# A change to a kernel

A Trainium2 kernel in Tile. Each change is traced through the code before it is run; then its result is given, and at the end why.

## The inputs

From the reference program:

~~~python
D_MODEL = 1024
BATCH = 1
SEQ = 512
DEPTH = 2
DA_HEADS = 4
DA_QK_DIM = 64
DA_V_DIM = 2 * DA_QK_DIM
RET_HEADS = 4
RET_QK_DIM = 64
RET_V_DIM = 64
RET_CHUNK = 128
SC_WIDTH = 256
SC_GROUPS = 4
CONV_W = 3
D_FF = 2816
REL_BUCKETS = 32
REL_MAX_DIST = 128
ROPE_THETA = 10000.0
Q_BLOCK = 128
EPS = 1e-6
N_BRANCH = 3
DA_QK_W = DA_HEADS * 2 * DA_QK_DIM
DA_V_W = DA_HEADS * DA_V_DIM
RET_QK_W = RET_HEADS * RET_QK_DIM
RET_V_W = RET_HEADS * RET_V_DIM
IN_SPLITS = (DA_QK_W, DA_QK_W, DA_V_W,
             RET_QK_W, RET_QK_W, RET_V_W, RET_V_W,
             SC_WIDTH, SC_WIDTH, SC_WIDTH,
             N_BRANCH * D_MODEL)
IN_WIDTH = 2 * DA_QK_W + DA_V_W + 2 * RET_QK_W + 2 * RET_V_W + 3 * SC_WIDTH + N_BRANCH * D_MODEL
kernel_name = "hybrid_gated_diffattn_retention_shortconv"
_drawn_inputs = setup_inputs
def setup_inputs(seed: int = 0) -> dict:
    key = jax.random.key(seed)
    ks = jax.random.split(key, 24)
    f32 = jnp.float32
    nrm = lambda k, shape, s: jax.random.normal(k, shape, f32) * s
    gain = lambda k, shape: 1.0 + 0.05 * jax.random.normal(k, shape, f32)
    return {
        "x": nrm(ks[0], (BATCH, SEQ, D_MODEL), 1.0),
        "rel_bias": nrm(ks[1], (REL_BUCKETS, DA_HEADS), 0.5),
        "norm_mix_g": gain(ks[2], (DEPTH, D_MODEL)),
        "w_in": nrm(ks[3], (DEPTH, D_MODEL, IN_WIDTH), D_MODEL ** -0.5),
        "b_gate": nrm(ks[4], (DEPTH, N_BRANCH * D_MODEL), 0.02),
        "da_q_norm_g": gain(ks[5], (DEPTH, DA_QK_DIM)),
        "da_k_norm_g": gain(ks[6], (DEPTH, DA_QK_DIM)),
        "da_lambda": nrm(ks[7], (DEPTH, 4, DA_QK_DIM), 0.1),
        "da_subln_g": gain(ks[8], (DEPTH, DA_V_DIM)),
        "ret_norm_g": gain(ks[9], (DEPTH, RET_V_DIM)),
        "sc_conv_w": nrm(ks[10], (DEPTH, CONV_W, SC_WIDTH), CONV_W ** -0.5),
        "sc_conv_b": nrm(ks[11], (DEPTH, SC_WIDTH), 0.02),
        "w_branch_da": nrm(ks[12], (DEPTH, DA_V_W, D_MODEL), DA_V_W ** -0.5),
        "w_branch_ret": nrm(ks[13], (DEPTH, RET_V_W, D_MODEL), RET_V_W ** -0.5),
        "w_branch_sc": nrm(ks[14], (DEPTH, SC_WIDTH, D_MODEL), SC_WIDTH ** -0.5),
        "w_out": nrm(ks[15], (DEPTH, D_MODEL, D_MODEL), 0.5 * D_MODEL ** -0.5),
        "norm_ffn_g": gain(ks[16], (DEPTH, D_MODEL)),
        "w_ffn_in": nrm(ks[17], (DEPTH, D_MODEL, 2 * D_FF), D_MODEL ** -0.5),
        "ffn_conv_w": nrm(ks[18], (DEPTH, CONV_W, D_FF), CONV_W ** -0.5),
        "ffn_conv_b": nrm(ks[19], (DEPTH, D_FF), 0.02),
        "w_ffn_out": nrm(ks[20], (DEPTH, D_FF, D_MODEL), 0.5 * D_FF ** -0.5),
    }
def setup_inputs(seed=0):
    import zlib
    import numpy as np
    out = dict(_drawn_inputs(seed))
    spreads = {}
    factors = {'b_gate': 8.0,
     'da_q_norm_g': 3.538,
     'da_k_norm_g': 3.935,
     'da_subln_g': 3.94,
     'ret_norm_g': 4.405,
     'sc_conv_b': 7.136,
     'ffn_conv_b': 7.273}
    for name, (base, spread) in spreads.items():
        noise = np.random.default_rng([zlib.crc32(name.encode()), seed]).standard_normal(out[name].shape)
        drawn = base * np.exp(spread * noise) if base else spread * noise
        out[name] = __import__('jax').numpy.asarray(drawn.astype(out[name].dtype))
    for name, factor in factors.items():
        out[name] = (out[name] * factor).astype(out[name].dtype)
    return out
~~~

## The kernel

This version passes the check below.

~~~python
import math
from contextlib import ExitStack
import numpy as np
import concourse.bass as bass
import concourse.tile as tile
from concourse import mybir
from concourse.masks import make_identity
from concourse._compat import with_exitstack
F32 = mybir.dt.float32
F32R = mybir.dt.float32r
I32 = mybir.dt.int32
AF = mybir.ActivationFunctionType
ALU = mybir.AluOpType
AX = mybir.AxisListType
PSUM = bass.MemoryType.PSUM
DRAM = bass.MemoryType.DRAM
P = 128
D = 1024
S = 512
DEPTH = 2
KT = D // P
ST = S // P
H = 4
DFF = 2816
FT = DFF // P
GROUPS = (8, 7, 7)
BUCKETS = 32
MAX_DIST = 128
EPS = 1e-6
BIG = 1.0e30
NTU = 30
STATS = 2
SOME = 5
COVER = 3.9
DONE = object()
HL = 3
G_MIX, G_FFN, B_GATE, G_Q, G_K, G_SUB, G_RET = 0, 8, 16, 40, 41, 42, 43
SC_W, SC_B, FF_W, FF_B, NPAR = 44, 50, 52, 118, 140
@with_exitstack
def trunk(ctx, tc, xT, wr, wh, wt, wda, wret, wsc, wo, wf, w2, par, lamp, relb, onehot, mask, rope, gtab, out):
    nc = tc.nc
    V, A, G, T = nc.vector, nc.scalar, nc.gpsimd, nc.tensor
    cp = ctx.enter_context(tc.tile_pool(name="cp", bufs=1))
    wp = ctx.enter_context(tc.tile_pool(name="wp", bufs=3))
    tp = ctx.enter_context(tc.tile_pool(name="tp", bufs=1))
    sp = ctx.enter_context(tc.tile_pool(name="sp", bufs=4))
    pm = ctx.enter_context(tc.tile_pool(name="pm", bufs=4, space=PSUM))
    pa = ctx.enter_context(tc.tile_pool(name="pa", bufs=4, space=PSUM))
    dr = ctx.enter_context(tc.tile_pool(name="dr", bufs=1, space=DRAM))
    def temp(name, w=S):
        return tp.tile([P, w], F32, tag="s", name=name, bufs=7, padded_shape=[P, S])
    def gslot(name):
        return tp.tile([P, S], F32, tag="g", name=name, bufs=10)
    def pairN(name):
        return tp.tile([P, 2, S], F32R, tag="N", name=name, bufs=10)
    def pairA(name, w=S):
        return tp.tile([P, 2, w], F32R, tag="aT", name=name, bufs=2, padded_shape=[P, 2, S])
    def wide(name, dt=F32R):
        return tp.tile([P, ST, 256], dt, tag="N", name=name, bufs=10)
    def run(steps):
        for _ in steps:
            pass
    def weave(first, second):
        due = 0.0
        for _ in first:
            due += COVER
            while due > 0.0:
                cost = next(second, None)
                if cost is None:
                    break
                due -= cost
        run(second)
    def staggered(tasks):
        t = 0
        while tasks:
            live = []
            for start, task in tasks:
                if start <= t and next(task, DONE) is DONE:
                    continue
                live.append((start, task))
            tasks = live
            t += 1
            yield
    def small(n, name):
        return sp.tile([P, n], F32, tag=f"s{n}", name=name, bufs=8)
    def main(name):
        return pm.tile([P, S], F32, tag="main", name=name)
    def aux(name):
        return pa.tile([P, S], F32, tag="aux", name=name)
    def weights(src, name):
        n = src.shape[1]
        with tc.high_priority():
            raw = wp.tile([P, n], F32, tag="raw", bufs=2, name="raw_" + name, padded_shape=[P, D])
            nc.sync.dma_start(raw, src)
            tag, bufs = ("", HL) if 2 * n > D else ("b", 2)
            hi, lo = [
                wp.tile([P, n], F32R, tag=t + tag, name=f"{t}_{name}", padded_shape=[P, D if n > D // 2 else D // 2], bufs=bufs)
                for t in ("hi", "lo")
            ]
            A.copy(hi, raw)
            V.tensor_tensor(lo, raw, hi.bitcast(F32), ALU.subtract)
        return hi, lo
    def mm3(o, a, b, start, stop):
        T.matmul(o, a[0], b[0], start=start, stop=False)
        T.matmul(o, a[0], b[1], start=False, stop=False)
        T.matmul(o, a[1], b[0], start=False, stop=stop)
    def split(src, hi, lo, g=None):
        if g is None:
            A.copy(hi, src)
            V.tensor_tensor(lo, src, hi.bitcast(F32), ALU.subtract)
        else:
            A.activation(hi, src, AF.Copy, scale=g)
            V.scalar_tensor_tensor(lo, src, g, hi.bitcast(F32), ALU.mult, ALU.subtract)
        return hi, lo
    def split2(src, t, g=None):
        n = src.shape[-1]
        return split(src, t[:, 0, :n], t[:, 1, :n], g)
    ident = cp.tile([P, P], F32, name="ident")
    make_identity(nc, ident)
    ones = cp.tile([P, P], F32, name="ones")
    G.memset(ones, 1.0)
    warm = cp.tile([P, 1], F32, name="warm")
    A.activation(warm, ones[:, 0:1], AF.Tanh)
    pars = []
    for l in range(DEPTH):
        p_ = cp.tile([P, NPAR], F32, name=f"par{l}")
        with tc.high_priority():
            nc.sync.dma_start(p_, par[l])
        pars.append(p_)
    x = [cp.tile([P, S], F32, name=f"x{k}") for k in range(KT)]
    def load_x(k):
        with tc.high_priority():
            nc.sync.dma_start(x[k], xT[:, k])
    rope_t = cp.tile([P, 2, ST, 64], F32, name="rope_t")
    gtab_t = cp.tile([P, ST, 8], F32, name="gtab_t")
    mask_t = cp.tile([P, P], F32, name="mask_t")
    bias_t = cp.tile([P, H, S], F32, name="bias_t")
    def constants():
        nc.sync.dma_start(gtab_t, gtab)
        nc.sync.dma_start(rope_t, rope)
        nc.sync.dma_start(mask_t, mask)
    def biases():
        rb = cp.tile([BUCKETS + 1, H], F32, name="rb")
        V.memset(rb[BUCKETS : BUCKETS + 1], -BIG)
        G.dma_start(rb[:BUCKETS], relb)
        line = dr.tile([H, 640], F32, name="line")
        for a, b in ((0, 512), (512, 640)):
            oh = temp(f"oh{a}", b - a)[: BUCKETS + 1]
            G.dma_start(oh, onehot[:, a:b])
            ps = aux(f"psb{a}")
            T.matmul(ps[:H, : b - a], rb, oh, start=True, stop=True)
            row = temp(f"line{a}", b - a)[:H]
            V.tensor_copy(row, ps[:H, : b - a])
            G.dma_start(line[:, a:b], row)
        skew = dr.tile([H, P * 640], F32, name="skew")
        G.dma_start(skew.rearrange("h (p n) -> h p n", n=640), line.unsqueeze(1).broadcast_to([H, P, 640]))
        src = skew[:, 127 : 127 + 639 * P].rearrange("h (p n) -> p h n", n=639)
        G.dma_start(bias_t, src[:, :, :S])
    pads = [cp.tile([P, S + 2], F32, name=f"pad{i}") for i in range(2)]
    for t in pads:
        G.memset(t[:, 0:2], 0.0)
    state = cp.tile([P, 2, ST - 1, P], F32R, name="state")
    G.memset(state.bitcast(F32), 0.0)
    qz = [cp.tile([P, ST, 2, P], F32R, name=f"qz{a}") for a in range(2)]
    for t in qz:
        G.memset(t.bitcast(F32), 0.0)
    def rsqrt(f, v, n, name):
        t = sp.tile([P, n], F32, tag=f"nt{n}", name=f"nt{name}", bufs=2)
        V.tensor_scalar(t.bitcast(I32), v.bitcast(I32), 1, None, ALU.logical_shift_right)
        V.tensor_scalar(f.bitcast(I32), t.bitcast(I32), -1.0, float(0x5F3759DF), ALU.mult, ALU.add)
        for _ in range(3):
            V.scalar_tensor_tensor(t, f, -0.5, f, ALU.mult, ALU.mult)
            V.tensor_tensor(t, t, v, ALU.mult)
            V.scalar_tensor_tensor(f, t, 1.5, f, ALU.add, ALU.mult)
    def split_x(l, which, name, k):
        hi = cp.tile([P, S], F32R, tag=f"xh{k}", name=f"xh{k}_{name}")
        lo = cp.tile([P, S], F32R, tag=f"xl{k}", name=f"xl{k}_{name}")
        return split(x[k], hi, lo, pars[l][:, which + k : which + k + 1])
    def norm_x(name):
        ss = temp(f"ss{name}")
        A.activation(ss, x[0], AF.Square)
        for k in range(1, KT):
            sq = temp(f"sq{k}{name}")
            A.activation(sq, x[k], AF.Square)
            V.tensor_tensor(ss, ss, sq, ALU.add)
        ps = aux(f"pss{name}")
        for st in range(ST):
            T.matmul(ps[:, st : st + 1], ss[:, st * P : (st + 1) * P], ones[:, 0:1], start=True, stop=True)
        ms = small(4, f"ms{name}")
        V.tensor_scalar(ms, ps[:, 0:4], 1.0 / D, EPS, ALU.mult, ALU.add)
        r = sp.tile([P, 4], F32, tag="r", name=f"r{name}", bufs=2)
        rsqrt(r, ms, 4, name)
        diag = temp(f"diag{name}")
        for st in range(ST):
            V.tensor_scalar(diag[:, st * P : (st + 1) * P], ident, r[:, st : st + 1], None, ALU.mult)
        pr = aux(f"pr{name}")
        T.matmul(pr, ones, diag, start=True, stop=True)
        rB = sp.tile([P, S], F32, tag="rB", name=f"rB{name}", bufs=1)
        A.copy(rB, pr)
        return r, rB
    def project(xg, ps, w):
        for k, xk in enumerate(xg):
            sl = slice(k * P, (k + 1) * P)
            mm3(ps, (w[0][:, sl], w[1][:, sl]), xk, k == 0, k == len(xg) - 1)
    def rms_cols(sq, n, scale, name):
        ms = small(n, f"ms{name}")
        V.tensor_reduce(ms, sq, AX.X, ALU.add)
        s = scale if isinstance(scale, float) else scale
        V.tensor_scalar(ms, ms, s, EPS, ALU.mult, ALU.add)
        f = small(n, f"f{name}")
        rsqrt(f, ms, n, name)
        return f
    def transposes(src, name):
        ps = aux(name)
        for st in range(ST):
            T.transpose(ps[:, st * P : (st + 1) * P], src(st), ident)
        return ps
    def conv(dst, padt, wcol, bcol):
        A.activation(dst, padt[:, 2 : S + 2], AF.Identity, bias=bcol, scale=wcol(2))
        V.scalar_tensor_tensor(dst, padt[:, 1 : S + 1], wcol(1), dst, ALU.mult, ALU.add)
        V.scalar_tensor_tensor(dst, padt[:, 0:S], wcol(0), dst, ALU.mult, ALU.add)
    def layer(l):
        pt = pars[l]
        L = f"L{l}"
        lam_init = 0.8 - 0.6 * math.exp(-0.3 * l)
        xg = []
        if l:
            xg = [split_x(l, G_MIX, f"m{L}", k) for k in range(KT)]
        def natural(src, w, name, evacuate):
            ps = [main(f"pn{name}{st}")[:, :w] for st in range(ST)]
            for u in range(4):
                new = range(len(xg), min(KT, (2, 4, KT, KT)[u]))
                for k in new:
                    load_x(k)
                hi, lo = weights(src[u], f"n{name}{u}")
                with tc.high_priority():
                    for k in new:
                        xg.append(split_x(l, G_MIX, f"m{L}", k))
                for st in range(ST):
                    cols = slice(st * P, (st + 1) * P)
                    for j in range(2):
                        k = 2 * u + j
                        sl = slice(j * w, (j + 1) * w)
                        mm3(
                            ps[st],
                            (xg[k][0][:, cols], xg[k][1][:, cols]),
                            (hi[:, sl], lo[:, sl]),
                            k == 0,
                            k == KT - 1,
                        )
                    if u == 3:
                        evacuate(st, ps[st])
                yield w / 100.0
        rr = []
        g8 = lambda t: t.rearrange("p (g d) -> p g d", d=64)
        def evacuate_rqk(st, ps):
            pre = temp(f"pre{st}{L}")
            V.tensor_tensor(g8(pre), g8(ps), rret[:, st].unsqueeze(2).broadcast_to([P, 8, 64]), ALU.mult)
            t = gslot(f"rr{st}{L}")
            tb = temp(f"tb{st}{L}")
            cs = rope_t[:, 0, st].unsqueeze(1).broadcast_to([P, 8, 64])
            sn = rope_t[:, 1, st].unsqueeze(1).broadcast_to([P, 8, 64])
            V.tensor_tensor(g8(t), g8(pre), cs, ALU.mult)
            V.tensor_tensor(g8(tb)[:, :, 0:32], g8(pre)[:, :, 32:64], sn[:, :, 0:32], ALU.mult)
            V.tensor_tensor(g8(tb)[:, :, 32:64], g8(pre)[:, :, 0:32], sn[:, :, 32:64], ALU.mult)
            V.tensor_tensor(t, t, tb, ALU.add)
            rr.append(t)
        first = natural(wr[l, 0], S, f"rqk{L}", evacuate_rqk)
        for _ in range(STATS):
            next(first)
        if not l:
            for _ in range(3 - STATS):
                next(first)
            constants()
        r, rB = norm_x(f"m{L}")
        r2 = small(4, f"r2{L}")
        V.tensor_tensor(r2, r, r, ALU.mult)
        V.tensor_scalar(r2, r2, 1.0 / 64, None, ALU.mult)
        rh = small(4, f"rh{L}")
        V.tensor_scalar(rh, r, 0.5, None, ALU.mult)
        rqk = sp.tile([P, ST, 2, 2], F32, tag="rqk", name=f"rqk{L}", bufs=2)
        rb_ = r.unsqueeze(2).broadcast_to([P, ST, 2])
        V.tensor_scalar(rqk[:, :, 0], rb_, -0.125, None, ALU.mult)
        V.tensor_scalar(rqk[:, :, 1], rb_, 1.0, None, ALU.mult)
        rret = sp.tile([P, ST, 8], F32, tag="rret", name=f"rret{L}", bufs=2)
        V.tensor_tensor(rret, gtab_t, r.unsqueeze(2).broadcast_to([P, ST, 8]), ALU.mult)
        run(first)
        if not l:
            biases()
        lpt = temp(f"lam{L}", 256).rearrange("p (a d) -> p a d", d=64)
        G.dma_start(lpt, lamp[l].partition_broadcast(P))
        lp = temp(f"lp{L}", 128).rearrange("p (a d) -> p a d", a=2)
        V.tensor_tensor(lp, lpt[:, 0::2], lpt[:, 1::2], ALU.mult)
        ls = small(2, f"ls{L}")
        V.tensor_reduce(ls, lp, AX.X, ALU.add)
        A.activation(ls, ls, AF.Exp)
        nlam = sp.tile([P, 1], F32, tag="nlam", name=f"nlam{L}", bufs=2)
        V.tensor_tensor(nlam, ls[:, 1:2], ls[:, 0:1], ALU.subtract)
        V.tensor_scalar(nlam, nlam, -lam_init, None, ALU.add)
        rv = [pairN(f"rv{b}{L}").rearrange("p a (s e) -> p a s e", s=2) for b in range(2)]
        sg = wide(f"sg{L}", F32)
        def evacuate_rvg(st, ps):
            A.activation(sg[:, st], ps[:, 256:512], AF.Tanh, scale=rh[:, st : st + 1])
            split(ps[:, 0:256], rv[st // 2][:, 0, st % 2], rv[st // 2][:, 1, st % 2], r[:, st : st + 1])
            V.scalar_tensor_tensor(sg[:, st], sg[:, st], 1.0, ps[:, 256:512], ALU.add, ALU.mult)
        run(natural(wr[l, 1], S, f"rvg{L}", evacuate_rvg))
        qkv = [None] * H
        def head_chunk(h):
            nat = wide(f"nat{h}{L}", F32)
            v = pairN(f"v{h}{L}")
            ms = small(16, f"msqk{h}{L}")
            def evacuate(st, ps):
                sl = slice(st * P, (st + 1) * P)
                A.copy(nat[:, st], ps[:, 0:256])
                A.activation(ps[:, 0:256], ps[:, 0:256], AF.Square)
                split(ps[:, 256:384], v[:, 0, sl], v[:, 1, sl], r[:, st : st + 1])
                V.tensor_reduce(ms[:, 4 * st : 4 * st + 4], g8(ps[:, 0:256]), AX.X, ALU.add)
            qkv[h] = nat, v
            yield from natural(wh[l, h], 384, f"h{h}{L}", evacuate)
            m4 = ms.rearrange("p (s g) -> p s g", g=4)
            V.tensor_tensor(m4, m4, r2.unsqueeze(2).broadcast_to([P, ST, 4]), ALU.mult)
            V.tensor_scalar(ms, ms, EPS, None, ALU.add)
            f = small(16, f"fqk{h}{L}")
            rsqrt(f, ms, 16, f"qk{h}{L}")
            yield 0.5
            V.tensor_tensor(f, f, rqk.rearrange("p s a b -> p (s a b)"), ALU.mult)
            n4 = nat.rearrange("p s (g d) -> p (s g) d", d=64)
            V.tensor_tensor(n4, n4, f.unsqueeze(2).broadcast_to([P, 16, 64]), ALU.mult)
        om = [None] * KT
        def attention(h):
            while not ready[h]:
                next(rest)
            nat, v = qkv[h]
            qk = []
            for n, gc in ((0, G_Q), (1, G_K)):
                ps = transposes(lambda st: nat[:, st, n * P : (n + 1) * P], f"pt{n}{h}{L}")
                qk.append(split2(ps, pairN(f"qk{n}{h}{L}"), pt[:, gc : gc + 1]))
            q, k = qk
            yield
            yield
            o = sp.tile([P, S], F32, tag="o", name=f"o{h}{L}", bufs=2)
            zs = sp.tile([P, 4], F32, tag="zs", name=f"zs{h}{L}", bufs=2)
            ms = sp.tile([P, 4], F32, tag="mso", name=f"mso{h}{L}", bufs=2)
            st_ = [{} for _ in range(ST)]
            def scores(i):
                W = (i + 1) * P
                nm = f"{h}{i}{L}"
                qs = slice(i * P, (i + 1) * P)
                z = small(2, f"z{nm}")
                e = []
                for m in range(2):
                    rows = slice(m * 64, (m + 1) * 64)
                    pS = aux(f"pS{m}{nm}")
                    mm3(pS[:, :W], (q[0][rows, qs], q[1][rows, qs]), (k[0][rows, :W], k[1][rows, :W]), True, True)
                    s_ = temp(f"s{m}{nm}", W)
                    mn = small(1, f"mn{m}{nm}")
                    V.tensor_tensor_reduce(s_, pS[:, :W], bias_t[:, h, S - W : S], 1.0, 3.0e38, ALU.add, ALU.min, mn)
                    A.activation(s_, s_, AF.Exp, bias=mn, scale=-1.0, accum_out=z[:, m : m + 1])
                    e.append(s_)
                st_[i].update(z=z, e=e)
            def combine(i):
                z, e = st_[i]["z"], st_[i]["e"]
                c = small(2, f"c{h}{i}{L}")
                V.reciprocal(c, z)
                V.tensor_copy(zs[:, i : i + 1], c[:, 0:1])
                V.scalar_tensor_tensor(c[:, 1:2], c[:, 1:2], nlam, z[:, 0:1], ALU.mult, ALU.mult)
                V.scalar_tensor_tensor(e[0], e[1], c[:, 1:2], e[0], ALU.mult, ALU.add)
            def turn(i):
                W = (i + 1) * P
                e = st_[i]["e"]
                pT = aux(f"pT{h}{i}{L}")
                for J in range(i + 1):
                    T.transpose(pT[:, J * P : (J + 1) * P], e[0][:, J * P : (J + 1) * P], ident)
                st_[i]["a"] = split2(pT[:, :W], pairA(f"aT{h}{i}{L}"))
            def values(i):
                if i % 2 == 0:
                    st_[0]["po"] = aux(f"po{i}{h}{L}").rearrange("p (i a e) -> p i a e", i=2, a=2)
                oi = st_[0]["po"][:, i % 2]
                ah, al = st_[i]["a"]
                qs = slice(i * P, (i + 1) * P)
                for J in range(i + 1):
                    js = slice(J * P, (J + 1) * P)
                    T.matmul(oi, ah[:, js], v[:, :, js], start=J == 0, stop=False)
                    T.matmul(oi[:, 0], al[:, js], v[:, 0, js], start=False, stop=J == i)
                A.copy(o[:, qs], oi[:, 0])
                V.tensor_tensor(o[:, qs], o[:, qs], oi[:, 1], ALU.add)
                A.activation(oi[:, 0], o[:, qs], AF.Square, scale=zs[:, i : i + 1], accum_out=ms[:, i : i + 1])
            for t in range(ST + 1):
                if t < ST:
                    scores(t)
                if t:
                    turn(t - 1)
                yield
                if t < ST:
                    combine(t)
                if t:
                    values(t - 1)
                yield
            V.tensor_scalar(ms, ms, 1.0 / P, EPS, ALU.mult, ALU.add)
            f = small(4, f"fo{h}{L}")
            rsqrt(f, ms, 4, f"o{h}{L}")
            V.scalar_tensor_tensor(f, f, 1.0 - lam_init, zs, ALU.mult, ALU.mult)
            V.tensor_tensor(
                o.rearrange("p (g d) -> p g d", d=P),
                o.rearrange("p (g d) -> p g d", d=P),
                f.unsqueeze(2).broadcast_to([P, 4, P]),
                ALU.mult,
            )
            yield
            yield
            ps = transposes(lambda st: o[:, st * P : (st + 1) * P], f"pto{h}{L}")
            om[h] = split2(ps, pairN(f"om{h}{L}"), pt[:, G_SUB : G_SUB + 1])
            yield
        kn = (wide(f"knh{L}"), wide(f"knl{L}"))
        def retention(p):
            if p == 0:
                for st in range(ST):
                    split(rr[st][:, 256:512], kn[0][:, st], kn[1][:, st])
            rT = []
            for c in (p, 2 + p):
                ps = transposes(lambda st: rr[st][:, c * P : (c + 1) * P], f"ptr{c}{L}")
                rT.append(split2(ps, pairN(f"rT{c}{L}")))
            rq, rk = rT
            for hh in range(2):
                b = slice(hh * 64, (hh + 1) * 64)
                A.copy(qz[0][b, :, hh], rq[0][b].bitcast(F32).rearrange("p (n i) -> p n i", n=ST))
                V.tensor_copy(qz[1][b, :, hh], rq[1][b].bitcast(F32).rearrange("p (n i) -> p n i", n=ST))
            yield
            yield
            es = slice(p * P, (p + 1) * P)
            pR = aux(f"pR{p}{L}")
            for m in range(ST - 1):
                kv = (kn[0][:, m, es], kn[1][:, m, es]), (rv[m // 2][:, 0, m % 2, es], rv[m // 2][:, 1, m % 2, es])
                mm3(pR[:, m * P : (m + 1) * P], *kv, True, True)
            R = temp(f"R{p}{L}", 3 * P)
            A.copy(R, pR[:, : 3 * P])
            V.tensor_tensor(R[:, P : 2 * P], R[:, P : 2 * P], R[:, 0:P], ALU.add)
            V.tensor_tensor(R[:, 2 * P : 3 * P], R[:, 2 * P : 3 * P], R[:, P : 2 * P], ALU.add)
            R3 = R.rearrange("p (n e) -> p n e", e=P)
            for hh in range(2):
                b = slice(hh * 64, (hh + 1) * 64)
                split(R3[b, :, b], state[b, 0, :, b], state[b, 1, :, b])
            o = temp(f"onr{p}{L}")
            ov = o.rearrange("p (n h d) -> p n h d", n=ST, h=2)
            PT = [None, None]
            def scores(b):
                pS = aux(f"pS{p}{b}{L}")
                for n in (2 * b, 2 * b + 1):
                    ns = slice(n * P, (n + 1) * P)
                    mm3(pS[:, n % 2 * 256 : n % 2 * 256 + 256], (rk[0][:, ns], rk[1][:, ns]), (qz[0][:, n], qz[1][:, n]), True, True)
                d_ = temp(f"rd{p}{b}{L}")
                V.tensor_tensor(
                    d_.rearrange("p (n i) -> p n i", n=ST),
                    pS.rearrange("p (n i) -> p n i", n=ST),
                    mask_t.unsqueeze(1).broadcast_to([P, ST, P]),
                    ALU.mult,
                )
                PT[b] = split2(d_, pairA(f"PT{p}{b}{L}"))
            def values(b):
                po = aux(f"por{p}{b}{L}").rearrange("p (n h a e) -> p n h a e", n=2, h=2, a=2)
                for n in (2 * b, 2 * b + 1):
                    ns = slice(n * P, (n + 1) * P)
                    on = po[:, n % 2]
                    for hh in range(2):
                        hs = slice((2 * p + hh) * 64, (2 * p + hh + 1) * 64)
                        cols = slice((n % 2 * 2 + hh) * P, (n % 2 * 2 + hh + 1) * P)
                        T.matmul(on[:, hh], PT[b][0][:, cols], rv[b][:, :, n % 2, hs], start=hh == 0, stop=False)
                        T.matmul(on[:, hh, 0], PT[b][1][:, cols], rv[b][:, 0, n % 2, hs], start=False, stop=n == 0 and hh == 1)
                    if n:
                        mm3(on[:, :, 0], (rq[0][:, ns], rq[1][:, ns]), (state[:, 0, n - 1], state[:, 1, n - 1]), False, True)
                oh = ov[:, 2 * b : 2 * b + 2]
                A.copy(oh, po[:, :, :, 0])
                V.tensor_tensor(oh, oh, po[:, :, :, 1], ALU.add)
            scores(0)
            yield
            scores(1)
            yield
            values(0)
            yield
            values(1)
            o8 = o.rearrange("p (g d) -> p g d", d=64)
            sq = temp(f"sqr{p}{L}")
            sqv = sq.rearrange("p (g d) -> p g d", d=64)
            A.activation(sqv, o8, AF.Square)
            f = rms_cols(sqv, 8, 1.0 / 64, f"r{p}{L}")
            yield
            fv = f.rearrange("p (n a) -> p n a", a=2)
            V.tensor_tensor(fv, fv, rh.unsqueeze(2).broadcast_to([P, ST, 2]), ALU.mult)
            V.tensor_tensor(o8, o8, f.unsqueeze(2).broadcast_to([P, 8, 64]), ALU.mult)
            onv = o.rearrange("p (n e) -> p n e", n=ST)
            V.tensor_tensor(onv, onv, sg[:, :, es], ALU.mult)
            yield
            yield
            ps = transposes(lambda st: o[:, st * P : (st + 1) * P], f"ptor{p}{L}")
            om[4 + p] = split2(ps, pairN(f"omr{p}{L}"), pt[:, G_RET : G_RET + 1])
            yield
        def proj_T(u, name):
            w = weights(wt[l, u], f"t{L}{u}")
            ps = main(f"pt{name}")
            project(xg, ps, w)
            return ps
        def shortconv(j):
            ev = []
            for b in (1, 2, 0):
                if ev:
                    yield 5.2
                e = gslot(f"sc{b}{j}{L}")
                V.tensor_tensor(e, proj_T(2 * b + j, f"sc{b}{j}{L}"), rB, ALU.mult)
                ev.append(e)
            padt = pads[j]
            V.tensor_tensor(padt[:, 2 : S + 2], ev[0], ev[1], ALU.mult)
            y = gslot(f"scy{j}{L}")
            wc = SC_W + 3 * j
            conv(y, padt, lambda t: pt[:, wc + t : wc + t + 1], pt[:, SC_B + j : SC_B + j + 1])
            V.tensor_tensor(y, y, ev[2], ALU.mult)
            om[6 + j] = split2(y, pairN(f"oms{j}{L}"))
            yield 5.2
        bh = sp.tile([P, 24], F32, tag="bh", name=f"bh{L}", bufs=1)
        V.tensor_scalar(bh, pt[:, B_GATE : B_GATE + 24], 0.5, None, ALU.mult)
        def gate(b, d):
            j = b * KT + d
            t = gslot(f"gt{j}{L}")
            V.tensor_tensor(t, proj_T(6 + j, f"g{j}{L}"), rB, ALU.mult)
            A.activation(t, t, AF.Tanh, bias=bh[:, j : j + 1], scale=0.5)
            return t
        def branch(t, d, b, w, ks, mats):
            ps = main(f"pb{d}{b}{L}")
            for n, k in enumerate(ks):
                sl = slice(k * P, (k + 1) * P)
                mm3(ps, (w[0][:, sl], w[1][:, sl]), mats[n], n == 0, n == len(ks) - 1)
            V.scalar_tensor_tensor(t, t, 1.0, ps, ALU.add, ALU.mult)
        acc = [None] * KT
        def side(b, src, mats):
            for d in range(KT):
                t = gate(b, d)
                yield 5.2
                if d % 2 == 0:
                    w = weights(src[l, d // 2], f"b{b}{L}{d}")
                branch(t, d, b, w, range(2 * (d % 2), 2 * (d % 2) + 2), mats())
                if acc[d] is None:
                    acc[d] = t
                else:
                    V.tensor_tensor(acc[d], acc[d], t, ALU.add)
                yield 1.3
        ready = [False] * H
        def filler():
            side2 = side(2, wsc, lambda: om[6:8])
            def some(n):
                for _ in range(n):
                    yield next(side2)
            between = (shortconv(0), shortconv(1), some(SOME))
            for h in range(H):
                yield from head_chunk(h)
                ready[h] = True
                if h < H - 1:
                    yield from between[h]
            yield from side2
            yield from side(1, wret, lambda: om[4:6])
        rest = filler()
        weave(staggered([(4 * p, retention(p)) for p in range(2)] + [(6 + 8 * h, attention(h)) for h in range(H)]), rest)
        y = []
        for d in range(KT):
            t = gate(0, d)
            branch(t, d, 0, weights(wda[l, d], f"bd{L}{d}"), range(4), om[0:4])
            V.tensor_tensor(t, acc[d], t, ALU.add)
            y.append(split2(t, pairN(f"y{d}{L}")))
        for e in range(KT):
            w = weights(wo[l, e], f"o{L}{e}")
            ps = main(f"po{e}{L}")
            project(y, ps, w)
            V.scalar_tensor_tensor(x[e], ps, 0.5, x[e], ALU.mult, ALU.add)
        xg = [split_x(l, G_FFN, f"f{L}", k) for k in range(KT)]
        rB = None
        f0 = 0
        for grp, width in enumerate(GROUPS):
            act = []
            for fi in range(width):
                f = f0 + fi
                ps = main(f"pg{f}{L}")
                project(xg, ps, weights(wf[l, 2 * f], f"fg{L}{f}"))
                if rB is None:
                    _, rB = norm_x(f"f{L}")
                padt = pads[f % 2]
                V.tensor_tensor(padt[:, 2 : S + 2], ps, rB, ALU.mult)
                c = temp(f"c{f}{L}")
                wc = FF_W + 3 * f
                conv(c, padt, lambda t: pt[:, wc + t : wc + t + 1], pt[:, FF_B + f : FF_B + f + 1])
                th = temp(f"fth{f}{L}")
                A.activation(th, c, AF.Tanh, scale=0.5)
                V.scalar_tensor_tensor(c, th, 1.0, c, ALU.add, ALU.mult)
                ps = main(f"pu{f}{L}")
                project(xg, ps, weights(wf[l, 2 * f + 1], f"fu{L}{f}"))
                u = temp(f"u{f}{L}")
                V.tensor_tensor(u, ps, rB, ALU.mult)
                V.tensor_tensor(u, u, c, ALU.mult)
                at = pairN(f"act{f}{L}")
                act.append(split2(u, at))
            for d in range(KT):
                w = weights(w2[l, d, :, f0 * P : (f0 + width) * P], f"w2{L}{grp}{d}")
                ps = main(f"p2{grp}{d}{L}")
                project(act, ps, w)
                V.scalar_tensor_tensor(x[d], ps, 0.5, x[d], ALU.mult, ALU.add)
                if l == DEPTH - 1 and grp == len(GROUPS) - 1:
                    nc.sync.dma_start(out[:, d], x[d])
            f0 += width
    for l in range(DEPTH):
        layer(l)
def _consts():
    f = np.float32
    onehot = np.zeros((BUCKETS + 1, 640), f)
    half = BUCKETS // 2
    for n in range(640):
        dist = 511 - n
        if dist < 0:
            onehot[BUCKETS, n] = -1.0
            continue
        b = dist
        if dist >= half:
            b = half + int(math.log(dist / half) / math.log(MAX_DIST / half) * (BUCKETS - half))
            b = min(b, BUCKETS - 1)
        onehot[b, n] = -1.0
    inv = (f(10000.0) ** (-np.arange(32, dtype=f) / f(32))).astype(f)
    ang = (np.arange(S, dtype=f)[:, None] * inv[None, :]).astype(f).astype(np.float64)
    cs, sn = np.cos(ang), np.sin(ang)
    table = np.stack([np.concatenate([cs, cs], 1), np.concatenate([-sn, sn], 1)], 0).astype(f)
    rope = np.ascontiguousarray(table.reshape(2, ST, P, 64).transpose(2, 0, 1, 3))
    mask = (np.arange(P)[None, :] >= np.arange(P)[:, None]).astype(f)
    pos = np.arange(S, dtype=np.float64)
    gtab = np.zeros((P, ST, 4, 2), f)
    for c in range(4):
        for b in range(2):
            g = np.float64(np.log1p(-(2.0 ** (-5.0 - (2 * (c % 2) + b)))))
            col = np.exp(g * pos) if c < 2 else np.exp(-g * pos) / 8.0
            gtab[:, :, c, b] = col.reshape(ST, P).T
    return onehot, mask, rope, gtab.reshape(P, ST, 8)
def _layout(i):
    C = np.ascontiguousarray
    def cols(w, n):
        L, kk, _ = w.shape
        return C(w.reshape(L, kk // P, P, n, P).transpose(0, 3, 2, 1, 4)).reshape(L, n, P, kk)
    w_in = i["w_in"]
    nat = np.concatenate([w_in[:, :, o + h * P : o + (h + 1) * P] for h in range(H) for o in (0, 512, 1024)], 2)
    def rows(w, n, width):
        return C(w.reshape(DEPTH, 4, 2, P, n, width).transpose(0, 4, 1, 3, 2, 5)).reshape(DEPTH, n, 4, P, 2 * width)
    def two(w):
        return C(cols(w, KT).reshape(DEPTH, 4, 2, P, 256).transpose(0, 1, 3, 2, 4)).reshape(DEPTH, 4, P, 512)
    a = {}
    a["xT"] = C(i["x"][0].T.reshape(KT, P, S).transpose(1, 0, 2))
    a["wr"] = rows(w_in[:, :, 1536:2560], 2, S)
    a["wh"] = rows(nat, H, 384)
    a["wt"] = cols(w_in[:, :, 2560:], NTU)
    a["wda"] = cols(i["w_branch_da"], KT)
    a["wret"] = two(i["w_branch_ret"])
    a["wsc"] = two(i["w_branch_sc"])
    a["wo"] = cols(i["w_out"], KT)
    wf = i["w_ffn_in"].reshape(DEPTH, KT, P, 2, FT, P).transpose(0, 4, 3, 2, 1, 5)
    a["wf"] = C(wf).reshape(DEPTH, 2 * FT, P, KT * P)
    a["w2"] = cols(i["w_ffn_out"], KT)
    par = np.zeros((DEPTH, P, NPAR), np.float32)
    par[:, :, G_MIX : G_MIX + 8] = i["norm_mix_g"].reshape(DEPTH, KT, P).transpose(0, 2, 1)
    par[:, :, G_FFN : G_FFN + 8] = i["norm_ffn_g"].reshape(DEPTH, KT, P).transpose(0, 2, 1)
    par[:, :, B_GATE : B_GATE + 24] = i["b_gate"].reshape(DEPTH, 24, P).transpose(0, 2, 1)
    par[:, :, G_Q] = np.concatenate([i["da_q_norm_g"]] * 2, 1)
    par[:, :, G_K] = np.concatenate([i["da_k_norm_g"]] * 2, 1)
    par[:, :, G_SUB] = i["da_subln_g"]
    par[:, :, G_RET] = np.concatenate([i["ret_norm_g"]] * 2, 1)
    par[:, :, SC_W : SC_W + 6] = i["sc_conv_w"].reshape(DEPTH, 3, 2, P).transpose(0, 3, 2, 1).reshape(DEPTH, P, 6)
    par[:, :, SC_B : SC_B + 2] = i["sc_conv_b"].reshape(DEPTH, 2, P).transpose(0, 2, 1)
    par[:, :, FF_W : FF_W + 66] = i["ffn_conv_w"].reshape(DEPTH, 3, FT, P).transpose(0, 3, 2, 1).reshape(DEPTH, P, 66)
    par[:, :, FF_B : FF_B + 22] = i["ffn_conv_b"].reshape(DEPTH, FT, P).transpose(0, 2, 1)
    a["par"] = par
    a["lamp"] = C(i["da_lambda"])
    a["relb"] = C(i["rel_bias"])
    a["onehot"], a["mask"], a["rope"], a["gtab"] = _consts()
    return a
_ORDER = ["xT", "wr", "wh", "wt", "wda", "wret", "wsc", "wo", "wf", "w2", "par", "lamp", "relb", "onehot", "mask", "rope", "gtab"]
def kernel(**inputs):
    import concourse.bacc as _bacc
    from concourse.bass_utils import run_bass_kernel_spmd as _run
    arrays = _layout({k: np.asarray(v) for k, v in inputs.items()})
    nc = _bacc.Bacc("TRN2", target_bir_lowering=False, num_devices=1)
    maps, args = {}, []
    for name in _ORDER:
        a = arrays[name]
        maps[f"in_{name}"] = a
        args.append(nc.dram_tensor(f"in_{name}", a.shape, mybir.dt.from_np(a.dtype), kind="ExternalInput").ap())
    args.append(nc.dram_tensor("out_0", (P, KT, S), F32, kind="ExternalOutput").ap())
    with tile.TileContext(nc, schedule_with_timeline_sim=True) as tc:
        trunk(tc, *args)
    r = _run(nc, [maps], core_ids=[0])
    got = r.results[0]["out_0"]
    return np.ascontiguousarray(got.transpose(1, 0, 2).reshape(D, S).T)[None]
~~~

## The check

Each version is built for the chip and then run in the instruction-level simulator with its race detector on. The run must end, and the outputs must be finite and agree with the reference within bounds. A version can fail by a data race, a semaphore race, a deadlock, NaN or inf, wrong values, a read of memory that it has not written, or a refusal by the build. The simulator fills memory that was never written with NaN and refuses most reads of bytes that still belong to an earlier tile. Tile gives a tile its slot at its first write; tiles of one tag take their slots in the order in which the code first writes them, while other ready work may be reordered; a deadlock over slots is found when the kernel is built. The race detector takes semaphore waits and drains, with what follows from them, as order. Queue order serves between TensorE's matmuls and transposes, except in the row-tile case below; on another engine it does not order a compute instruction's write after an earlier compute instruction's read, whatever the distance. It also counts as data races, when nothing orders them, two engines on one PSUM bank and 32-partition quadrant, reads included; two matmuls from different row tiles of one tiling mode into one bank and quadrant; and two Pool instructions in which different Q7 cores both read or both write the same 16 partitions, the cores being counted from each operand's start partition. A wait on an engine's compute instruction covers its earlier compute instructions. Most reads of SBUF or PSUM bytes last written under another tensor's name are refused, padding included.

## Change 1, to the kernel above

~~~diff
--- before.py
+++ after.py
@@ -30,6 +30,8 @@
 BIG = 1.0e30
 NTU = 30
 STATS = 2
+WARM = 11
+SINGLE = 1
 SOME = 5
 COVER = 3.9
 DONE = object()
@@ -50,7 +52,7 @@
     def temp(name, w=S):
         return tp.tile([P, w], F32, tag="s", name=name, bufs=7, padded_shape=[P, S])
     def gslot(name):
-        return tp.tile([P, S], F32, tag="g", name=name, bufs=10)
+        return tp.tile([P, S], F32, tag="g", name=name, bufs=8)
     def pairN(name):
         return tp.tile([P, 2, S], F32R, tag="N", name=name, bufs=10)
     def pairA(name, w=S):
@@ -87,19 +89,30 @@
         return pm.tile([P, S], F32, tag="main", name=name)
     def aux(name):
         return pa.tile([P, S], F32, tag="aux", name=name)
-    def weights(src, name):
+    starting = [True]
+    def ordered(i):
+        if starting[0]:
+            tc.keep_in_program_order(i)
+        return i
+    def load_w(src, name):
         n = src.shape[1]
         with tc.high_priority():
             raw = wp.tile([P, n], F32, tag="raw", bufs=2, name="raw_" + name, padded_shape=[P, D])
-            nc.sync.dma_start(raw, src)
+            ordered(nc.sync.dma_start(raw, src))
+        return raw
+    def split_w(raw, name):
+        n = raw.shape[1]
+        with tc.high_priority():
             tag, bufs = ("", HL) if 2 * n > D else ("b", 2)
             hi, lo = [
                 wp.tile([P, n], F32R, tag=t + tag, name=f"{t}_{name}", padded_shape=[P, D if n > D // 2 else D // 2], bufs=bufs)
                 for t in ("hi", "lo")
             ]
-            A.copy(hi, raw)
-            V.tensor_tensor(lo, raw, hi.bitcast(F32), ALU.subtract)
+            (A.copy(hi, raw))
+            (V.tensor_tensor(lo, raw, hi.bitcast(F32), ALU.subtract))
         return hi, lo
+    def weights(src, name):
+        return split_w(load_w(src, name), name)
     def mm3(o, a, b, start, stop):
         T.matmul(o, a[0], b[0], start=start, stop=False)
         T.matmul(o, a[0], b[1], start=False, stop=False)
@@ -109,8 +122,8 @@
             A.copy(hi, src)
             V.tensor_tensor(lo, src, hi.bitcast(F32), ALU.subtract)
         else:
-            A.activation(hi, src, AF.Copy, scale=g)
-            V.scalar_tensor_tensor(lo, src, g, hi.bitcast(F32), ALU.mult, ALU.subtract)
+            (A.activation(hi, src, AF.Copy, scale=g))
+            (V.scalar_tensor_tensor(lo, src, g, hi.bitcast(F32), ALU.mult, ALU.subtract))
         return hi, lo
     def split2(src, t, g=None):
         n = src.shape[-1]
@@ -121,21 +134,23 @@
     G.memset(ones, 1.0)
     warm = cp.tile([P, 1], F32, name="warm")
     A.activation(warm, ones[:, 0:1], AF.Tanh)
-    pars = []
-    for l in range(DEPTH):
-        p_ = cp.tile([P, NPAR], F32, name=f"par{l}")
-        with tc.high_priority():
-            nc.sync.dma_start(p_, par[l])
-        pars.append(p_)
+    ps = pa.tile([P, S], F32, tag="aux", name="ps_warm")
+    for _ in range(WARM):
+        T.matmul(ps[:, :P], ones, ones, start=True, stop=True)
+    pars = [cp.tile([P, NPAR], F32, name=f"par{l}") for l in range(DEPTH)]
+    with tc.high_priority():
+        ordered(nc.sync.dma_start(pars[0], par[0]))
     x = [cp.tile([P, S], F32, name=f"x{k}") for k in range(KT)]
     def load_x(k):
         with tc.high_priority():
-            nc.sync.dma_start(x[k], xT[:, k])
+            ordered(nc.sync.dma_start(x[k], xT[:, k]))
     rope_t = cp.tile([P, 2, ST, 64], F32, name="rope_t")
     gtab_t = cp.tile([P, ST, 8], F32, name="gtab_t")
     mask_t = cp.tile([P, P], F32, name="mask_t")
     bias_t = cp.tile([P, H, S], F32, name="bias_t")
     def constants():
+        for l in range(1, DEPTH):
+            nc.sync.dma_start(pars[l], par[l])
         nc.sync.dma_start(gtab_t, gtab)
         nc.sync.dma_start(rope_t, rope)
         nc.sync.dma_start(mask_t, mask)
@@ -229,27 +244,31 @@
         def natural(src, w, name, evacuate):
             ps = [main(f"pn{name}{st}")[:, :w] for st in range(ST)]
             for u in range(4):
-                new = range(len(xg), min(KT, (2, 4, KT, KT)[u]))
-                for k in new:
-                    load_x(k)
-                hi, lo = weights(src[u], f"n{name}{u}")
-                with tc.high_priority():
+                for ks in (((2 * u,), (2 * u + 1,)) if u < SINGLE and len(xg) < KT else ((2 * u, 2 * u + 1),)):
+                    new = range(len(xg), max(len(xg), KT if ks[-1] == 5 else ks[-1] + 1))
                     for k in new:
-                        xg.append(split_x(l, G_MIX, f"m{L}", k))
-                for st in range(ST):
-                    cols = slice(st * P, (st + 1) * P)
-                    for j in range(2):
-                        k = 2 * u + j
-                        sl = slice(j * w, (j + 1) * w)
-                        mm3(
-                            ps[st],
-                            (xg[k][0][:, cols], xg[k][1][:, cols]),
-                            (hi[:, sl], lo[:, sl]),
-                            k == 0,
-                            k == KT - 1,
-                        )
-                    if u == 3:
-                        evacuate(st, ps[st])
+                        load_x(k)
+                    cols = slice((ks[0] % 2) * w, (ks[-1] % 2 + 1) * w)
+                    raw = load_w(src[u, :, cols], f"n{name}{ks[0]}")
+                    with tc.high_priority():
+                        for k in new:
+                            xg.append(split_x(l, G_MIX, f"m{L}", k))
+                    hi, lo = split_w(raw, f"n{name}{ks[0]}")
+                    if len(xg) == KT:
+                        starting[0] = False
+                    for st in range(ST):
+                        cols = slice(st * P, (st + 1) * P)
+                        for j, k in enumerate(ks):
+                            sl = slice(j * w, (j + 1) * w)
+                            mm3(
+                                ps[st],
+                                (xg[k][0][:, cols], xg[k][1][:, cols]),
+                                (hi[:, sl], lo[:, sl]),
+                                k == 0,
+                                k == KT - 1,
+                            )
+                        if ks[-1] == KT - 1:
+                            evacuate(st, ps[st])
                 yield w / 100.0
         rr = []
         g8 = lambda t: t.rearrange("p (g d) -> p g d", d=64)
@@ -331,11 +350,21 @@
             while not ready[h]:
                 next(rest)
             nat, v = qkv[h]
-            qk = []
-            for n, gc in ((0, G_Q), (1, G_K)):
-                ps = transposes(lambda st: nat[:, st, n * P : (n + 1) * P], f"pt{n}{h}{L}")
-                qk.append(split2(ps, pairN(f"qk{n}{h}{L}"), pt[:, gc : gc + 1]))
-            q, k = qk
+            halves = slice(0, 64), slice(64, P)
+            gq, gk = pt[:, G_Q : G_Q + 1], pt[:, G_K : G_K + 1]
+            qs2, kh2 = pairN(f"q{h}{L}"), pairN(f"k{h}{L}")
+            kl = tp.tile([P, S], F32R, tag="kl", name=f"kl{h}{L}", bufs=2)
+            ps = transposes(lambda st: nat[:, st, 0:P], f"pt0{h}{L}")
+            for m in range(2):
+                a, b = halves[m], halves[1 - m]
+                A.activation(qs2[a, m], ps[a], AF.Copy, scale=gq[a])
+                V.scalar_tensor_tensor(qs2[b, m], ps[a], gq[a], qs2[a, m].bitcast(F32), ALU.mult, ALU.subtract)
+            ps = transposes(lambda st: nat[:, st, P : 2 * P], f"pt1{h}{L}")
+            for m in range(2):
+                a, b = halves[m], halves[1 - m]
+                A.activation(kh2[a, m], ps[a], AF.Copy, scale=gk[a])
+                A.activation(kh2[b, m], ps[a], AF.Copy, scale=gk[a])
+                V.scalar_tensor_tensor(kl[a], ps[a], gk[a], kh2[a, m].bitcast(F32), ALU.mult, ALU.subtract)
             yield
             yield
             o = sp.tile([P, S], F32, tag="o", name=f"o{h}{L}", bufs=2)
@@ -348,10 +377,12 @@
                 qs = slice(i * P, (i + 1) * P)
                 z = small(2, f"z{nm}")
                 e = []
+                pS2 = [aux(f"pS{m}{nm}") for m in range(2)]
                 for m in range(2):
-                    rows = slice(m * 64, (m + 1) * 64)
-                    pS = aux(f"pS{m}{nm}")
-                    mm3(pS[:, :W], (q[0][rows, qs], q[1][rows, qs]), (k[0][rows, :W], k[1][rows, :W]), True, True)
+                    T.matmul(pS2[m][:, :W], qs2[:, m, qs], kh2[:, m, :W], start=True, stop=False)
+                for m in range(2):
+                    T.matmul(pS2[m][:, :W], qs2[halves[m], m, qs], kl[halves[m], :W], start=False, stop=True)
+                for m, pS in enumerate(pS2):
                     s_ = temp(f"s{m}{nm}", W)
                     mn = small(1, f"mn{m}{nm}")
                     V.tensor_tensor_reduce(s_, pS[:, :W], bias_t[:, h, S - W : S], 1.0, 3.0e38, ALU.add, ALU.min, mn)
~~~

### Trace

**Step 1. Inventory, in diff order.**
- Constants `WARM = 11` and `SINGLE = 1` are added.
- `gslot`: SBUF tag "g" goes from 10 slots to 8, each [128, 512] fp32, 2 KiB per partition.
- `weights` is split into `load_w` (raw tile and DMA) and `split_w` (hi/lo). `ordered` calls `tc.keep_in_program_order` while `starting[0]` holds.
- `split`: parentheses only.
- Prologue: 11 matmuls into a new aux tile `ps_warm`; the `pars[1]` load moves into `constants()`.
- `natural`: trip u = 0 may run as two single-k pieces with half-width weight loads.
- `attention`: `qk` pairs give way to `qs2`, `kh2` (tag "N") and `kl` (new tag "kl", 2 slots of 2 KiB). Q and K halves are written across partitions.
- `scores`: two aux tiles are open at once; three matmuls per map become two.

**Step 2. SBUF space.** Tag "g" loses 2 × 2 KiB = 4096 bytes per partition and tag "kl" adds 2 × 2 KiB = 4096 bytes. `qs2` and `kh2` take two "N" tiles where `qk` took two. The half-width raw tiles keep `padded_shape=[P, D]`, so the total does not grow.

**Step 3. The loop in `natural`.** Layer 0, `rqk`, w = 512, `xg` empty.
- u = 0: ks is (0,) then (1,). For (0,), `new` = range(0, 1) and `cols` = 0:512; for (1,), `new` = range(1, 2) and `cols` = 512:1024. `raw` has n = 512, so `split_w` takes tag "b" with 2 slots. The index `sl` is 0:512 with j = 0, matching the loaded half.
- u = 1: ks = (2, 3), `new` = range(2, 4), `cols` = 0:1024.
- u = 2: `ks[-1] == 5` gives `new` = range(4, 8). `len(xg)` reaches 8 and `starting[0]` becomes False.
- u = 3: `new` = range(8, 8), empty; `evacuate` runs since `ks[-1]` is 7.

Could the start flag misfire? `k == 0` occurs once per `ps[st]` and `k == KT - 1` once, so each group opens and closes once. The yield still comes once per u, so the `STATS` counting is undisturbed.

**Step 4. Parameters and warm-up.** Does layer 1 read `pars[1]` before it is written? `constants()` runs under `if not l`, before `layer(1)` is traced, and Tile follows that read after the DMA. The matmuls on `ones` follow `G.memset(ones, 1.0)`. `ps_warm` has no reader, and its last accessor is the eleventh matmul, so its aux slot comes back. The body of `keep_in_program_order` is not printed, so nothing is rested on it.

**Step 5. New Q and K algebra.** m = 0: a = 0:64, b = 64:128.
- `qs2[0:64, 0]` receives hi(q0), and `qs2[64:128, 0]` receives q0·g − hi(q0).
- `kh2[0:64, 0]` and `kh2[64:128, 0]` both receive hi(k0), and `kl[0:64]` its remainder.

The K = 128 matmul gives qhi·khi + qlo·khi; the K = 64 matmul adds qhi·klo. Those are the three products of `mm3`. m = 1 mirrors this with a = 64:128. All of `qs2`, `kh2` and `kl` is written before the matmuls.

The input operands of each `scalar_tensor_tensor` share one start partition (0 or 64); only one tensor input is in PSUM, while the other and the scalar are in SBUF. There are not two SBUF tensor inputs, so the Trainium skill's hang condition for Vector instructions is not reached.

**Step 6. PSUM banks in `scores`.** `pS2[0]` and `pS2[1]` are live together and so hold different banks. Does one bank take two row tiles of one mode? `pS2[0]` takes a 128-row matmul and then rows 0:64; `pS2[1]` takes a 128-row matmul and then rows 64:128. The 64-row tiles of the two maps go to different banks. The flags are `start=True, stop=False` and then `start=False, stop=True`, one group per bank.

**Step 7. Aux slots.** What stays open across a yield? Only `po`, from `values(0)` to `values(1)` and from `values(2)` to `values(3)`. Counted in ticks of one attention that is 5 to 7 and 9 to 11; the next head starts 8 ticks later, and its own `po` opens at tick 13. The worst point is one `po` plus two `pS`, three of four slots.

**Step 8. Tag "g" with 8 slots.** What holds these slots? `rr` takes four, read last in `retention(1)` during its first tick. `shortconv` takes `ev` (three) and `y`, released at its end. `gate` takes `t`, and in `side`:

`if acc[d] is None: acc[d] = t`

So `side2` turns its own `t` tiles into `acc`, for d = 0 to 7. Each `acc[d]` is last read in the later loop, at `V.tensor_tensor(t, acc[d], t, ALU.add)` after `gate(0, d)`.

Trips of `side(2, ...)`:
- d = 0: `acc[0]`, one slot held.
- d = 3: four slots held.
- d = 7: `acc[0]` to `acc[7]`, all eight slots held.

Then `yield from side(1, wret, ...)`, d = 0: `gate(1, 0)` calls `gslot("gt8...")`, first written by `V.tensor_tensor(t, proj_T(...), rB, ALU.mult)`. That is a ninth live tile. With 10 slots there were two to spare; with 8 there is none.

**Step 9. Can a slot come free by another route?** `acc[0]` is released only after the `gate(0, 0)` trip reads it. That trip needs its own "g" tile, whose first write comes after `gt8` in tag order. It also reads `acc[0]` after the addition `V.tensor_tensor(acc[d], acc[d], t, ALU.add)`, which itself needs `gt8`. So `gt8` waits for `acc[0]`, whose release waits for `gt8`. Reordering other ready work does not help, because the tag keeps first-write order and all eight owners are `acc` tiles. No hunk moves `acc` to another tag.

Could the filler stop before `side(1)`? `weave` ends with `run(second)`, which traces it completely.

**Step 10. Weighing.** Steps 2 to 7 closed without a fault. The "g" cycle is certain on every schedule, already in layer 0, and is met when slots are allotted at build time. Nothing printed gives an earlier refusal of an operand. The forecast is a deadlock over the eight "g" slots, at the first `gate` of `side(1)`.

Verdict before the run: it deadlocks (chance of passing: 3 in 100).

### Result

The version deadlocked.

~~~text
DeadlockException: Deadlock detected!
Tile bhL1_6782 (needed by I-6783, InstTensorScalarPtr from kernel.py::550) is waiting for a slot of tag 'bh' of pool 'sp' (bufs=1); all of that tag's slots are held by bhL0_565.
Tile gt8L0_2733 (needed by I-2765, InstTensorTensor from kernel.py::554) is waiting for a slot of tag 'g' of pool 'tp' (bufs=8); all of that tag's slots are held by gt16L0_1817, gt17L0_1877, gt18L0_1979, gt19L0_2321, gt20L0_2408, gt21L0_2497, gt22L0_2591, gt23L0_2650.
Tile ptg10L0_2877 (needed by I-2878, InstMatmult from kernel.py::117) is waiting for a slot of tag 'main' of pool 'pm' (bufs=4); all of that tag's slots are held by pb01L0_2795, pb11L0_2861, ptg8L0_2740, ptg9L0_2826.
Tile raw_b1L06_3123 (needed by I-3124, InstDMACopy from kernel.py::101) is waiting for a slot of tag 'raw' of pool 'wp' (bufs=2); all of that tag's slots are held by raw_tL019_3047, raw_tL020_3090.
Tile hi_tL019_3049 (needed by I-3051, InstTensorCopy from kernel.py::111) is waiting for a slot of tag 'hi' of pool 'wp' (bufs=3); all of that tag's slots are held by hi_tL016_2873, hi_tL017_2949, hi_tL018_3000.
If the tiles on a line above must be live at the same time, raise bufs= for their tag or give some of them another tag.
  line 719, in kernel: with tile.TileContext(nc, schedule_with_timeline_sim=True) as tc:
~~~

## Trying a fix

Steps 8 and 9 found it: `gt8L0_2733` waits for tag 'g' (bufs=8), held by `gt16L0` to `gt23L0`, the eight `acc` tiles. A ninth slot is needed; one `kl` slot pays its 2 KiB, because `scores(3)` of one head is traced before the next head writes `kl`.

~~~diff
--- before.py
+++ after.py
@@ -53,5 +53,5 @@
         return tp.tile([P, w], F32, tag="s", name=name, bufs=7, padded_shape=[P, S])
     def gslot(name):
-        return tp.tile([P, S], F32, tag="g", name=name, bufs=8)
+        return tp.tile([P, S], F32, tag="g", name=name, bufs=9)
     def pairN(name):
         return tp.tile([P, 2, S], F32R, tag="N", name=name, bufs=10)
@@ -354,5 +354,5 @@
             gq, gk = pt[:, G_Q : G_Q + 1], pt[:, G_K : G_K + 1]
             qs2, kh2 = pairN(f"q{h}{L}"), pairN(f"k{h}{L}")
-            kl = tp.tile([P, S], F32R, tag="kl", name=f"kl{h}{L}", bufs=2)
+            kl = tp.tile([P, S], F32R, tag="kl", name=f"kl{h}{L}", bufs=1)
             ps = transposes(lambda st: nat[:, st, 0:P], f"pt0{h}{L}")
             for m in range(2):
~~~

Eight `acc` tiles plus one gate tile make nine, in `side(1)` and in the last loop alike; `rr` with one `shortconv` needs at most eight. Nine 'g' slots and one 'kl' slot take 20480 bytes, as ten 'g' slots did. The new risk is the single `kl`: heads start 8 ticks apart, and `scores(3)` runs in that same tick but earlier in the task list. What the deadlock hid, such as races or values, remains a smaller risk. Chance of passing: 86 in 100.

The patched version passed the check.

The run confirms that nine "g" slots and one `kl` slot build and pass the check; the patched version was not run on a chip. The patch cures the fault, since the working tile now has a slot beside the eight `acc` tiles. It gives up one of the two "g" slots that the change saved, and the overlap that a second `kl` slot allowed between heads. Neither line was run alone.

## Why change 1 failed

The check's text gives the rule: tiles of one tag are first written in the order of the code, and a deadlock over slots is found at build. So a tag needs as many slots as tiles that must be live together. The kernel's `bufs=10` had room for eight `acc` tiles and one working tile, with one slot spare. The message's other four lines likely follow from this wait.

On a chip. The build stops while the instructions are being ordered, so no program exists and nothing reaches a chip.

The trace in hindsight. The forecast of a deadlock was right, and steps 8 and 9 decided it. The "two to spare" of step 8 are counted beyond the eight `acc` tiles, and the working tile takes one of them. The deadlock alone does not settle steps 5 and 6; the patched version, which alters only the number of `kl` slots in the attention lines, shows that the check accepts them.

To carry over. When a change lowers `bufs` on a tag, or keeps more of its tiles alive, count the tiles that must be live together, such as those that a list like `acc` keeps for a later loop and the working tile needed while they are held, and compare the sum with `bufs`.
